# A change to a kernel

A Trainium2 kernel in Tile. Each change is traced through the code before it is run; then its result is given, and at the end why.

## The inputs

From the reference program:

~~~python
D_MODEL = 1024
BATCH = 1
SEQ = 256
DEPTH = 2
N_A_LAYERS = DEPTH // 2
N_B_LAYERS = DEPTH - N_A_LAYERS
N_DENSE_FFN = (DEPTH + 1) // 2
N_MOE_FFN = DEPTH // 2
RMS_EPS = 1e-6
ROPE_THETA = 500000.0
NEG_INF = -1e30
MLA_HEADS = 16
MLA_NOPE_DIM = 64
MLA_ROPE_DIM = 32
MLA_V_DIM = 64
MLA_Q_LORA = 384
MLA_KV_LORA = 256
MLA_QK_DIM = MLA_NOPE_DIM + MLA_ROPE_DIM
MLA_DOWN_DIM = MLA_Q_LORA + MLA_KV_LORA + MLA_ROPE_DIM
Q_BLOCK = 128
DSW_BRANCHES = ((128, 1), (512, 4), (2048, 16))
N_BR = len(DSW_BRANCHES)
DSW_HEADS = 16
DSW_HEAD_DIM = 64
DSW_ROT_DIM = DSW_HEAD_DIM // 4
DSW_WIDTH = DSW_HEADS * DSW_HEAD_DIM
DSW_BLOCK = 128
FFN_DIM = 2816
N_EXPERTS = 8
TOP_K = 2
EXPERT_DIM = 3584
kernel_name = "yoco_mla_dilated_moe_trunk"
_drawn_inputs = setup_inputs
def setup_inputs(seed: int = 0) -> dict:
    key = jax.random.key(seed)
    ks = iter(jax.random.split(key, 32))
    def w(shape, fan_in):
        return jax.random.normal(next(ks), shape, jnp.float32) * (fan_in ** -0.5)
    def gain(shape):
        return 1.0 + 0.05 * jax.random.normal(next(ks), shape, jnp.float32)
    x = jax.random.normal(next(ks), (BATCH, SEQ, D_MODEL), jnp.float32)
    offs = jax.random.randint(next(ks), (BATCH, 1), 0, 8192, dtype=jnp.int32)
    positions = offs + jnp.arange(SEQ, dtype=jnp.int32)[None, :]
    return {
        "x": x,
        "positions": positions,
        "norm_attn": gain((DEPTH, D_MODEL)),
        "norm_ffn": gain((DEPTH, D_MODEL)),
        "mla_w_down": w((N_A_LAYERS, D_MODEL, MLA_DOWN_DIM), D_MODEL),
        "mla_q_norm": gain((N_A_LAYERS, MLA_Q_LORA)),
        "mla_w_uq": w((N_A_LAYERS, MLA_Q_LORA, MLA_HEADS * MLA_QK_DIM), MLA_Q_LORA),
        "mla_kv_norm": gain((N_A_LAYERS, MLA_KV_LORA)),
        "mla_w_ukv": w((N_A_LAYERS, MLA_KV_LORA, MLA_HEADS * (MLA_NOPE_DIM + MLA_V_DIM)), MLA_KV_LORA),
        "mla_w_o": w((N_A_LAYERS, MLA_HEADS * MLA_V_DIM, D_MODEL), MLA_HEADS * MLA_V_DIM),
        "dsw_kv_norm": gain((D_MODEL,)),
        "dsw_w_kv": w((D_MODEL, 2 * N_BR * DSW_WIDTH), D_MODEL),
        "dsw_w_q": w((N_B_LAYERS, D_MODEL, N_BR * DSW_WIDTH), D_MODEL),
        "dsw_w_o": w((N_B_LAYERS, DSW_WIDTH, D_MODEL), DSW_WIDTH),
        "ffn_w_gate": w((N_DENSE_FFN, D_MODEL, FFN_DIM), D_MODEL),
        "ffn_w_up": w((N_DENSE_FFN, D_MODEL, FFN_DIM), D_MODEL),
        "ffn_w_down": w((N_DENSE_FFN, FFN_DIM, D_MODEL), FFN_DIM),
        "moe_router": w((N_MOE_FFN, D_MODEL, N_EXPERTS), D_MODEL),
        "moe_w_gate": w((N_MOE_FFN, N_EXPERTS, D_MODEL, EXPERT_DIM), D_MODEL),
        "moe_w_up": w((N_MOE_FFN, N_EXPERTS, D_MODEL, EXPERT_DIM), D_MODEL),
        "moe_w_down": w((N_MOE_FFN, N_EXPERTS, EXPERT_DIM, D_MODEL), EXPERT_DIM),
        "final_norm": gain((D_MODEL,)),
    }
def setup_inputs(seed=0):
    import zlib
    import numpy as np
    out = dict(_drawn_inputs(seed))
    spreads = {}
    factors = {}
    for name, (base, spread) in spreads.items():
        noise = np.random.default_rng([zlib.crc32(name.encode()), seed]).standard_normal(out[name].shape)
        drawn = base * np.exp(spread * noise) if base else spread * noise
        out[name] = __import__('jax').numpy.asarray(drawn.astype(out[name].dtype))
    for name, factor in factors.items():
        out[name] = (out[name] * factor).astype(out[name].dtype)
    return out
~~~

## The kernel

This version passes the check below. Parts that the changes do not touch are left out, as marked.

~~~python
import math
from collections import deque
from contextlib import ExitStack
import numpy as np
import concourse.bass as bass
import concourse.bacc as bacc
import concourse.tile as tile
from concourse import mybir
F32 = mybir.dt.float32
F32R = mybir.dt.float32r
BF16 = mybir.dt.bfloat16
I32 = mybir.dt.int32
AF = mybir.ActivationFunctionType
OP = mybir.AluOpType
AX = mybir.AxisListType
PSUM = bass.MemoryType.PSUM
P = 128
T = 256
NT = T // P
D = 1024
KD = D // P
EPS = 1e-6
THETA = 500000.0
NEG = -1e30
MLA_H, NOPE, ROPE, VD = 16, 64, 32, 64
QL, KVL = 384, 256
BR = ((128, 1), (512, 4), (2048, 16))
NBR, DH, HD, ROT = 3, 16, 64, 16
DK = T + P
FFN = 2816
FCH = [512] * 5 + [256]
FK = FFN // P
NE, ED = 8, 3584
EC = ED // 512
C_ID = 0
C_IOTA = 128
C_TIE = C_IOTA + 128
C_FREQ = C_TIE + 64
C_ROW = C_FREQ + 2
C_N = C_ROW + 1
HALVES = (slice(0, 512), slice(512, 1024))
def _constants():
    c = np.zeros((P, C_N), np.float32)
    i = np.arange(P)
    c[:, C_ID:C_ID + P] = np.eye(P)
    m = np.zeros((P, T + NT * DK), np.float32)
    m[:, P:T] = np.where(i[None] <= i[:, None], 0.0, NEG)
    tok = 4 * (np.arange(T) % 64) + np.arange(T) // 64
    for tt in range(NT):
        q = tok[tt * P:(tt + 1) * P]
        key = np.concatenate([np.tile(tok, (P, 1)), np.tile(q.reshape(2, 64).repeat(64, 0), (1, 2))], 1)
        br = np.zeros((P, DK), int)
        br[:64, T:], br[64:, T:] = np.repeat([1, 2], 64), np.repeat([2, 1], 64)
        window, dil = np.array(BR)[br].transpose(2, 0, 1)
        dist = q[:, None] - key
        ok = (dist >= 0) & (dist <= window) & (dist % dil == 0)
        m[:, T + tt * DK:T + (tt + 1) * DK] = np.where(ok, 0.0, NEG)
    c[:, C_IOTA:C_IOTA + P] = i[None]
    c[:, C_ROW] = i
    e = np.arange(NE)
    c[:, C_TIE:C_TIE + 64] = np.where(e[None] < e[:, None], 0.0, np.finfo(np.float32).tiny).reshape(1, 64)
    for j, (half, groups) in enumerate(((ROPE // 2, (0, ROPE // 2)), (ROT // 2, (0,)))):
        f = np.power(np.float32(THETA), -np.arange(half, dtype=np.float32) * np.float32(1.0 / half))
        for s in range(0, P, 64):
            for g in groups:
                c[s + g:s + g + half, C_FREQ + j] = -f
                c[s + 32 + g:s + 32 + g + half, C_FREQ + j] = f
    return c, m
RS, PS = 2048, 1024
RAW, RAW_MORE, HL = 5, 6, 5
WARM = 16
FTAIL = 4
class Stream:
    def __init__(self, nc):
        self.nc = nc
        self.tiles, self.pieces = [], []
        self.free = deque()
        self.raw, self.left = {}, {}
        self.n_dma = self.n_split = self.n_taken = 0
        self.ready = deque()
        self.halves = None
    def add(self, src, ks, n):
        i = len(self.tiles)
        self.tiles.append((src, sum(ks) * n))
        at = 0
        for k in ks:
            self.pieces.append((i, at, k, n))
            at += k * n
        self.left[i] = len(ks)
    def add_raw(self, pool, n, tag="raw"):
        self.free.extend([(pool, tag)] * n)
        self.load()
    def load(self):
        while self.n_dma < len(self.tiles) and self.free:
            src, n = self.tiles[self.n_dma]
            pool = self.free.popleft()
            t = pool[0].tile([P, RS], F32, name="raw", tag=pool[1])
            self.nc.sync.dma_start(t[:, :n], src)
            self.raw[self.n_dma] = (t, pool)
            self.n_dma += 1
    def split(self):
        if self.n_split >= len(self.pieces):
            return False
        i, at, k, n = self.pieces[self.n_split]
        if i not in self.raw:
            return False
        t, pool = self.raw[i]
        s = k * n
        wh = self.halves.tile([P, PS], F32R, name="wh")
        wl = self.halves.tile([P, PS], F32R, name="wl")
        self.nc.scalar.copy(wh[:, :s], t[:, at:at + s])
        self.nc.vector.tensor_sub(wl[:, :s], t[:, at:at + s], wh[:, :s].bitcast(F32))
        self.ready.append((wh, wl))
        self.n_split += 1
        self.left[i] -= 1
        if not self.left[i]:
            del self.raw[i]
            self.free.append(pool)
            self.load()
        return True
    def take(self):
        self.n_taken += 1
        while self.n_split < self.n_taken + HL - 2 and self.split():
            pass
        _, _, k, n = self.pieces[self.n_taken - 1]
        wh, wl = self.ready.popleft()
        return wh[:, :k * n].rearrange("p (k n) -> p k n", k=k), wl[:, :k * n].rearrange("p (k n) -> p k n", k=k), k
def rest_of_experts(nc, tc, a, h, x, over, psum, sb, ident):
    V, A, PE = nc.vector, nc.scalar, nc.tensor
    xT = sb.tile([P, KD, T], F32, name="xT")
    for tt in range(NT):
        for j in range(2):
            b = psum.tile([P, 512], F32, name="b4", tag="b4")
            for k in range(4):
                PE.transpose(b[:, k * P:(k + 1) * P], x[:, tt, (4 * j + k) * P:(4 * j + k + 1) * P], ident)
            V.tensor_copy(xT[:, 4 * j:4 * j + 4, tt * P:(tt + 1) * P], b.rearrange("p (k t) -> p k t", k=4))
    for e in range(NE):
        with tc.For_i(0, EC) as c:
            w = {}
            for nm in ("moe_gate", "moe_up", "moe_down"):
                w[nm] = sb.tile([P, 2, RS], F32, name=nm)
                nc.sync.dma_start(w[nm], a[nm][e, bass.ds(c, 1)].rearrange("c t p n -> p (c t) n"))
                w[nm] = w[nm].rearrange("p t n -> p (t n)")
            for tt in range(NT):
                ps = []
                for i, nm in enumerate(("moe_gate", "moe_up")):
                    b = psum.tile([P, 512], F32, name=f"b{i}", tag=f"b{i}")
                    for k in range(KD):
                        PE.matmul(b, xT[:, k, tt * P:(tt + 1) * P], w[nm][:, k * 512:(k + 1) * 512], start=k == 0, stop=k == KD - 1)
                    ps.append(b)
                sg = sb.tile([P, 512], F32, name="sg")
                A.activation(sg, ps[0], AF.Silu)
                V.tensor_mul(sg, ps[1], sg)
                b = psum.tile([P, 512], F32, name="b2", tag="b2")
                for k in range(4):
                    PE.transpose(b[:, k * P:(k + 1) * P], sg[:, k * P:(k + 1) * P], ident)
                hT = sb.tile([P, 512], F32, name="hT")
                A.copy(hT, b)
                for n in range(2):
                    b = psum.tile([P, 512], F32, name="b3", tag="b3")
                    for k in range(4):
                        PE.matmul(b, hT[:, k * P:(k + 1) * P], w["moe_down"][:, (4 * n + k) * 512:(4 * n + k + 1) * 512],
                                  start=k == 0, stop=k == 3)
                    y = h[:, tt, n * 512:(n + 1) * 512]
                    V.scalar_tensor_tensor(y, b, over[:, tt, e:e + 1], y, op0=OP.mult, op1=OP.add)
def build(nc, tc, ctx, a, out):
    def pool(stack, name, bufs=1, space=None):
        kw = {} if space is None else {"space": space}
        return stack.enter_context(tc.tile_pool(name=name, bufs=bufs, reuse_waits="tile", **kw))
    const = pool(ctx, "const")
    psum = pool(ctx, "psum", 1, PSUM)
    state = pool(ctx, "state")
    gains = pool(ctx, "gains")
    tiny = pool(ctx, "tiny", 3)
    V, A, G, PE = nc.vector, nc.scalar, nc.gpsimd, nc.tensor
    S = Stream(nc)
    def add_tiles(w, n):
        per, m = w.shape[2] // n, PS // n
        for t in range(w.shape[0]):
            S.add(w[t], [min(m, per - i) for i in range(0, per, m)], n)
    w = a["w_down_q"]
    for i in range(2):
        S.add(w[0, :, i * 2 * QL:(i + 1) * 2 * QL], [2], QL)
    add_tiles(w[1:], QL)
    add_tiles(a["w_down_kv"], 288)
    for g in range(4):
        add_tiles(a["w_uq"][g:g + 1], 384)
# ... lines 188 to 190 left out
    for n in FCH:
        for w in ("ffn_gate", "ffn_up"):
            add_tiles(a[w][t:t + KD * n // RS], n)
        t += KD * n // RS
    add_tiles(a["ffn_down"], D)
    for g in range(8):
# ... lines 197 to 200 left out
    for i, (e, c) in enumerate(order):
        add_tiles(a["moe_gate"][e, c], 512)
        add_tiles(a["moe_up"][e, c], 512)
        if i:
            add_tiles(a["moe_down"][order[i - 1]], 512)
    w = a["moe_down"][order[-1]]
    add_tiles(w[:1], 512)
    for i in range(2):
        S.add(w[1, :, i * D:(i + 1) * D], [2], 512)
    raw = pool(ctx, "raw", RAW)
    S.halves = pool(ctx, "halves", HL)
    late = pool(ctx, "raw_late", 2)
    xt_pool = pool(ctx, "xt", 1)
    mla = ExitStack()
    mw = pool(mla, "mla_work")
    h = state.tile([P, NT, D], F32, name="h")
    xs = a["x"].rearrange("(t p) d -> p t d", p=P)
    cst = const.tile([P, C_N], F32, name="cst")
    def gain(name, pl=None, tag=None):
        src = a["gain_" + name]
        t = gains.tile([P, D], F32, name="gain") if pl is None else pl.tile([P, src.shape[0]], F32, name=tag or "gain_" + name)
        n = src.shape[0]
        nc.sync.dma_start(t[:, :n], bass.AP(tensor=src.tensor, offset=src.offset, ap=[[0, P], [1, n]]))
        return t
    nc.sync.dma_start(h[:, 0], xs[:, 0])
    nc.sync.dma_start(cst[:, :P], a["cst"][:, :P])
    gT = mw.tile([P, KD], F32, name="gT")
    nc.sync.dma_start(gT, a["gains_T"][:, :KD])
    gT2 = const.tile([P, 2, KD], F32, name="gT2")
    S.add_raw(raw, 2)
    nc.sync.dma_start(h[:, 1], xs[:, 1])
    nc.sync.dma_start(cst[:, P:], a["cst"][:, P:])
    S.add_raw(raw, 1)
    def positions(j, work):
        t = work.tile([P, T], I32, name="pos")
        src = a["positions"]
        nc.sync.dma_start(t, bass.AP(tensor=src.tensor, offset=src.offset + j * T, ap=[[0, P], [1, T]]))
        return t
    pos = positions(0, mw)
    nc.sync.dma_start(gT2.rearrange("p g k -> p (g k)"), a["gains_T"][:, KD:])
    S.add_raw(raw, RAW - 3)
    rt = const.tile([P, KD, 2 * NE], F32R, name="rt")
    ident = cst[:, C_ID:C_ID + P]
    iota = cst[:, C_IOTA:C_IOTA + P]
    half = const.tile([P, 2], F32, name="half")
    V.memset(half, -0.5)
    def bank(i, w=512):
        return psum.tile([P, 512], F32, name=f"b{i}", tag=f"b{i}")
    def mm3(o, xh, xl, wh, wl, start, stop):
        PE.matmul(o, xl, wh, start=start, stop=False)
        PE.matmul(o, xh, wh, start=False, stop=False)
        PE.matmul(o, xh, wl, start=False, stop=stop)
    def split_to(hi, lo, src):
        return A.copy(hi, src), V.tensor_sub(lo, src, hi.bitcast(F32))
    def rms(src, n, junk, eps):
        ssq = tiny.tile([P, 1], F32, name="ssq")
        A.activation(junk, src, AF.Square, accum_out=ssq)
        ms = tiny.tile([P, 1], F32, name="ms")
        V.tensor_scalar(ms, ssq, 1.0 / n, eps, op0=OP.mult, op1=OP.add)
        r = tiny.tile([P, 1], F32, name="r")
        G.tensor_tensor(r, ms, half[:, :1], op=OP.pow)
        return r
    def scaled(o, src, r, g):
        V.scalar_tensor_tensor(o, src, r, g, op0=OP.mult, op1=OP.mult)
    def to_halves(x, hi, lo, tt, classes=1):
        n = P // classes
        if classes == 1:
            hi, lo = (t[:, :, tt * n:(tt + 1) * n] for t in (hi, lo))
        else:
            hi, lo = (t.rearrange("p k (c i) -> p k c i", c=classes)[..., tt * n:(tt + 1) * n] for t in (hi, lo))
            x = x.rearrange("p k (i c) -> p k c i", c=classes)
        return split_to(hi, lo, x)
    def to_T(src, xh, xl, tt, banks):
        for j, b in enumerate(banks):
            for k in range(4):
                PE.transpose(b[:, k * P:(k + 1) * P], src[:, (4 * j + k) * P:(4 * j + k + 1) * P], ident)
            ks = slice(4 * j, 4 * j + 4)
            to_halves(b.rearrange("p (k t) -> p k t", k=4), xh[:, ks], xl[:, ks], tt)
    def mean(ssq):
        ms = tiny.tile([P, 1], F32, name="ms")
        V.scalar_tensor_tensor(ms, ssq[:, :1], EPS, ssq[:, 1:], op0=OP.add, op1=OP.add)
        return ms
    def root(ms):
        r = tiny.tile([P, 1], F32, name="r")
        G.tensor_tensor(r, ms, half[:, :1], op=OP.pow)
        return r
    def square_of_h(tt, n, junk, ssq):
        A.activation(junk, h[:, tt, HALVES[n]], AF.Square, scale=1.0 / 32, accum_out=ssq[:, n:n + 1])
    def mean_of_h(tt, junks):
        ssq = tiny.tile([P, 2], F32, name="ssq2")
        for n, junk in enumerate(junks):
            square_of_h(tt, n, junk, ssq)
        return mean(ssq)
    def rms_of_h(tt, junk):
        return root(mean_of_h(tt, [junk[:, cols] for cols in HALVES]))
    def norm_T(g, dst, banks):
        with tc.high_priority():
            xn = xt_pool.tile([P, NT, D], F32, name="xn", tag="o")
            for tt in range(NT):
                r = rms_of_h(tt, xn[:, tt])
                for cols in HALVES:
                    scaled(xn[:, tt, cols], h[:, tt, cols], r, g[:, cols])
                to_T(xn[:, tt], *dst, tt, [bank(b) for b in banks[tt]])
    def gained_T(gains, banks, classes=1):
        x = xt_pool.tile([P, NT, KD, P], F32, name="xn", tag="o")
        parts = []
        with tc.high_priority():
            for tt in range(NT):
                for j, b in enumerate(banks[tt]):
                    b = bank(b)
                    for k in range(4):
                        PE.transpose(b[:, k * P:(k + 1) * P], h[:, tt, (4 * j + k) * P:(4 * j + k + 1) * P], ident)
                    parts.append((tt, slice(4 * j, 4 * j + 4), b.rearrange("p (k t) -> p k t", k=4)))
        after = ()
        for g, dst in gains:
            with ExitStack() as order:
                if after:
                    for i in after:
                        order.enter_context(tc.issue_after(i.ins))
                else:
                    order.enter_context(tc.high_priority())
                for tt, ks, b in parts:
                    V.tensor_mul(x[:, tt, ks], b, g[:, ks, None].to_broadcast([P, 4, P]))
                    after = to_halves(x[:, tt, ks], *(d[:, ks] for d in dst), tt, classes)
    def xt(name):
        return tuple(xt_pool.tile([P, KD, T], F32R, name=f"{name}{s}", tag=f"xa{s}") for s in "hl")
    def natural(x, k, tt):
        return x[:, k, tt * P:(tt + 1) * P]
    def of_halves(x, k, tt):
        return natural(x[k // 4], k % 4, tt)
    def proj(outs, xh, xl, kk, n, step=None, of=natural):
        c = 0
        while c < kk:
            wh, wl, k = S.take()
            for tt in range(NT):
                for i in range(k):
                    mm3(outs[tt][:, :n], of(xh, c + i, tt), of(xl, c + i, tt), wh[:, i], wl[:, i], c + i == 0, c + i == kk - 1)
            c += k
            if step:
                step()
    def proj_T(banks, xh, xl, kk, n, step=None, taken=()):
        c, m = 0, n // P
        taken = deque(taken)
        while c < kk:
            wh, wl, k = taken.popleft() if taken else S.take()
            for j in range(m):
                o = banks[j // 2][:, j % 2 * T:j % 2 * T + T]
# ... lines 348 to 357 left out
    def out_proj(oh, ol, kk, banks, tail, step):
        ws = []
        for c in range(kk):
            step(c)
            wh, wl, _ = S.take()
            ws.append((c, wh, wl))
            if c < kk - tail:
                out_mm(oh, ol, kk, banks, ws, range(NT))
                ws = []
        for tt in range(NT):
            for n in range(2):
                out_mm(oh, ol, kk, banks, ws, [tt], [n])
                with tc.high_priority():
                    V.tensor_add(h[:, tt, n * 512:(n + 1) * 512], banks[tt][n], h[:, tt, n * 512:(n + 1) * 512])
    def out_mm(oh, ol, kk, banks, ws, tts, ns=range(2)):
        for c, wh, wl in ws:
            for tt in tts:
                for n in ns:
                    mm3(banks[tt][n], oh[:, c, tt * P:(tt + 1) * P], ol[:, c, tt * P:(tt + 1) * P],
                        wh[:, 0, n * 512:(n + 1) * 512], wl[:, 0, n * 512:(n + 1) * 512], c == 0, c == kk - 1)
    bg = deque()
    def run(n=1):
        while bg and n > 0:
            bg.popleft()()
            n -= 1
    def swapped(o, src):
        for r in range(0, P, 32):
            A.copy(o[r:r + 32], src[r ^ 32:(r ^ 32) + 32])
    zero = mw.tile([P, 512], BF16, name="zero")
    V.memset(zero, 0.0)
    b = bank(7)
    for _ in range(WARM):
        PE.matmul(b, zero[:, :P], zero, start=True, stop=True)
    x0 = xt("x0")
    gained_T([(gT, x0)], ((4, 5), (6, 7)))
    junk = mw.tile([P, 512], F32, name="junk")
    r0, eps0 = [], []
    for tt in range(NT):
        ms = mean_of_h(tt, [junk, junk])
        eps0.append(mw.tile([P, 1], F32, name=f"eps{tt}"))
        V.tensor_scalar(eps0[tt], ms, EPS, None, op0=OP.mult)
        r0.append(root(ms))
    g_lora = gain("lora", mw)
    causal = mw.tile([P, T], F32, name="causal")
    nc.sync.dma_start(causal, a["masks"][:, :T])
    def angles(j, pos, co, si, work):
        ang = work.tile([P, T], F32, name="ang")
        ki = work.tile([P, T], I32, name="ki")
        kf = work.tile([P, T], F32, name="kf")
        V.tensor_copy(ang, pos)
        V.tensor_scalar(ang, ang, cst[:, C_FREQ + j:C_FREQ + j + 1], None, op0=OP.mult)
        V.tensor_scalar(ki, ang, 1.0 / (2 * math.pi), None, op0=OP.mult)
        V.tensor_copy(kf, ki)
        for part in (6.28125, 1.93500518798828125e-3, 3.01991598195675e-07):
            V.scalar_tensor_tensor(ang, kf, -part, ang, op0=OP.mult, op1=OP.add)
        V.tensor_scalar(ang, ang, 3.1415925, -3.1415925, op0=OP.min, op1=OP.max)
        V.tensor_scalar(co, ang, -1.0, None, op0=OP.mult)
        V.tensor_max(co, co, ang)
        V.tensor_scalar(co, co, -1.0, math.pi / 2, op0=OP.mult, op1=OP.add)
        A.activation(si, ang, AF.Sin)
        A.activation(co, co, AF.Sin)
    acos = mw.tile([P, T], F32, name="acos")
    asin = mw.tile([P, T], F32, name="asin")
    krp = mw.tile([P, NT, P], F32, name="krp")
    G.memset(krp, 0.0)
    kT2 = [mw.tile([P, 4, T], F32, name=f"kT{i}") for i in range(2)]
    cT = late.tile([P, RS], F32R, name="raw").rearrange("p (k t) -> p k t", k=KD)
    cqT = cT[:, :3], cT[:, 3:6]
    cT = late.tile([P, RS], F32R, name="raw").rearrange("p (k t) -> p k t", k=KD)
    ckvT = cT[:, :2], cT[:, 2:4]
    bq = [bank(0), bank(1)]
    proj(bq, *x0, KD, QL)
    angles(0, pos, acos, asin, mw)
    bkv = [bank(2), bank(3)]
    def lora(src, n, g, dst, b, tt):
        cn = mw.tile([P, QL], F32, name="cn", bufs=2)
        with tc.high_priority():
            r = rms(src, n, cn[:, :n], eps0[tt])
            scaled(cn[:, :n], src, r, g)
        return lambda: lora_T(cn, n, dst, b, tt)
    def lora_T(cn, n, dst, b, tt):
        k = n // P
        with tc.high_priority():
            for i in range(k):
                PE.transpose(b[:, i * P:(i + 1) * P], cn[:, i * P:(i + 1) * P], ident)
            split_to(dst[0][:, :, tt * P:(tt + 1) * P], dst[1][:, :, tt * P:(tt + 1) * P],
                     b[:, :n].rearrange("p (k t) -> p k t", k=k))
# ... lines 445 to 449 left out
    for tt in range(NT):
        later.append(lora(bkv[tt][:, :KVL], KVL, g_lora[:, QL:QL + KVL], ckvT, bank(4 + tt), tt))
        src = bkv[tt][:, KVL:KVL + ROPE].rearrange("p (s d) -> p s d", s=2)
        for at in (0, 64 + ROPE // 2):
# ... lines 454 to 456 left out
    def mla_turned(dsts, src):
        t = mw.tile([P, T], F32, name="turn", bufs=2)
        u = mw.tile([P, T], F32, name="turnu", bufs=2)
        swapped(u, src)
        V.tensor_mul(t, src, acos)
        V.tensor_mul(u, u, asin)
        for rows, dst in zip((slice(0, 64), slice(64, P)), dsts):
            V.tensor_add(dst, *(x[rows, None].to_broadcast([64, dst.shape[1], T]) for x in (t, u)))
    def keys_turned():
        b = bank(5)
        for tt in range(NT):
            PE.transpose(b[:, tt * P:(tt + 1) * P], krp[:, tt], ident)
        mla_turned([kT2[0][64:, j::2] for j in range(2)], b[:, :T])
        G.tensor_copy(kT2[1][64:], kT2[0][64:])
    bg.append(keys_turned)
    pj = [0]
    def next_bank():
        pj[0] = (pj[0] + 1) % 4
        return bank((0, 1, 2, 4)[pj[0]])
    oTh, oTl = (mw.tile([P, KD, T], F32R, name=f"oT{s}") for s in "hl")
    mla_scale = 1.0 / math.sqrt(NOPE + ROPE)
    qTs, kTs, vs = {}, {}, {}
    def softmax(pt, src, mask, scale, neg, sm):
        V.tensor_tensor_reduce(pt, src, mask, scale=-scale, scalar=1e30, op0=OP.add, op1=OP.min, accum_out=neg)
        A.activation(pt, pt, AF.Exp, bias=neg, scale=-1.0, accum_out=sm)
    def mla_pair(hg, pr):
        c = {}
        def scores():
# ... lines 485 to 491 left out
            neg = mw.tile([P, 4], F32, name="neg", bufs=4)
            sm = mw.tile([P, 4], F32, name="sm", bufs=4)
            pt = mw.tile([P, 2, 384], F32, name="pt", bufs=2)
            for s in range(2):
                for qt in range(NT):
                    n = (qt + 1) * P
                    m = causal[:, P:] if qt == 0 else causal
                    i = 2 * s + qt
                    softmax(pt[:, s, qt * P:qt * P + n], b[s][:, qt * P:qt * P + n], m, mla_scale,
                            neg[:, i:i + 1], sm[:, i:i + 1])
            c["pt"], c["sm"] = pt, sm
        def norm():
            rc = mw.tile([P, 4], F32, name="rc", bufs=4)
            V.reciprocal(rc, c["sm"])
            for s in range(2):
                for qt in range(NT):
                    n = (qt + 1) * P
                    i = 2 * s + qt
                    x = c["pt"][:, s, qt * P:qt * P + n]
                    V.tensor_scalar(x, x, rc[:, i:i + 1], None, op0=OP.mult)
        def trans(s):
            def go():
                b = bank(5)
                pt = c["pt"]
                for i, at in enumerate((0, 1, 2)):
                    PE.transpose(b[:, i * P:(i + 1) * P], pt[:, s, at * P:(at + 1) * P], ident)
                pT = mw.tile([P, 384], F32, name="pT", bufs=3)
                (A.copy if s else V.tensor_copy)(pT, b[:, :384])
                c[s] = pT
            return go
        def av():
            b = bank(3)
            for kt in range(NT):
                for s in range(2):
                    v = vs[hg][:, kt, 2 * pr + s]
                    if kt == 0:
                        PE.matmul(b[64 * s:64 * s + 64, :T], v, c[s][:, :T], start=True, stop=False)
                    else:
                        PE.matmul(b[64 * s:64 * s + 64, P:T], v, c[s][:, T:], start=False, stop=True)
            split_to(oTh[:, 2 * hg + pr], oTl[:, 2 * hg + pr], b[:, :T])
        return [scores, norm, trans(0), trans(1), av]
    def interleave(x, y, lag):
        o = []
        for i in range(max(len(x), len(y) + lag)):
            if i < len(x):
                o.append(x[i])
            if 0 <= i - lag < len(y):
                o.append(y[i - lag])
        return o
    for hg in range(4):
        qb = [next_bank(), next_bank()]
        proj_T(qb, *cqT, 3, 384)
        qTs[hg] = mw.tile([P, 4, T], F32, name="qT", bufs=2)
# ... lines 545 to 551 left out
        for tt in range(NT):
# ... lines 553 to 556 left out
        vs[hg] = mw.tile([P, NT, 4, VD], F32, name="v", bufs=2)
# ... lines 558 to 564 left out
    last = 5
    out_proj(oTh, oTl, KD, [[bank(0), bank(1)], [bank(2), bank(4)]], KD - last, lambda c: run(99 if c >= last else 2))
    mla.close()
    ffn = ExitStack()
    fw = pool(ffn, "ffn_work")
    g_ffn0 = gain("ffn0")
    x1 = xt("x1")
    norm_T(g_ffn0, x1, ((3, 5), (6, 7)))
    fT = tuple(fw.tile([P, FK, T], F32R, name=f"fT{s}") for s in "hl")
    turns = gains.tile([P, D], F32, name="gain")
# ... lines 575 to 577 left out
    for n in FCH:
        for i in range(2):
            b = [bank(2 * i), bank(2 * i + 1)][:n // 256 if f0 else 2]
            if f0:
                proj_T(b, *x1, KD, n, run)
            else:
                proj(b, *x1, KD, n, run)
            if not i:
                sg = []
                for j, t in enumerate(b):
                    sg.append(fw.tile([P, 512], F32, name=f"sg{j}"))
                    A.activation(sg[j], t, AF.Silu)
        hb = []
        for j, t in enumerate(b):
            hb.append(fw.tile([P, 512], F32, name=f"hb{j}", bufs=2))
            V.tensor_mul(hb[j], t, sg[j])
            if f0:
                k = slice(f0 + 2 * j, f0 + 2 * j + 2)
                split_to(fT[0][:, k], fT[1][:, k], hb[j].rearrange("p (k t) -> p k t", k=2))
        if not f0:
            bg.extend(lambda tt=tt, hb=hb: to_T(hb[tt], fT[0], fT[1], tt, [bank(4 + tt)]) for tt in range(NT))
            bg.append(lambda: angles(1, pos, dcos, dsin, fw))
        f0 += n // P
    out_proj(*fT, FK, [[bank(6), bank(7)], [bank(0), bank(1)]], FTAIL, lambda c: run())
    ffn.close()
    dsw = ExitStack()
    dx = pool(dsw, "dsw_x")
    xq = tuple(late.tile([P, RS], F32R, name="raw").rearrange("p (k t) -> p k t", k=KD) for _ in "hl")
    masks = dx.tile([P, NT * DK], F32, name="masks")
    nc.sync.dma_start(masks, a["masks"][:, T:])
    router = dx.tile([P, KD, NE], F32, name="router")
    nc.sync.dma_start(router.rearrange("p k e -> p (k e)"), a["router"])
    xkv = xt("xkv")
    gained_T([(gT2[:, 0], xkv), (gT2[:, 1], xq)], ((4, 5), (2, 3)), 4)
    rcol = dx.tile([P, NT], F32, name="rcol")
    rs = []
    for tt in range(NT):
        rs.append(dx.tile([P, P], F32, name=f"rs{tt}"))
        r = root(mean_of_h(tt, [bank(6), bank(7)]))
        V.tensor_copy(rs[tt], r.to_broadcast([P, P]))
    def factors():
        b = bank(3)
        for tt in range(NT):
            PE.matmul(b[:, :T].rearrange("p (c i) -> p c i", c=4)[..., tt * 32:tt * 32 + 32], rs[tt],
                      ident.rearrange("p (i c) -> p c i", c=4), start=True, stop=True)
        row = dx.tile([P, T], F32, name="row")
        V.tensor_copy(row, b[:, :T])
        for t in (dcos, dsin):
            V.tensor_mul(t, t, row)
        for tt in range(NT):
            PE.transpose(b[:, T + tt * P:T + (tt + 1) * P], row[:, tt * P:(tt + 1) * P], ident)
        V.tensor_copy(rcol, b[:, T:].rearrange("p (t n) -> p t n", t=NT)[:, :, 0])
    bg.append(factors)
    bg.append(lambda: split_to(rt[:, :, :NE], rt[:, :, NE:], router))
    dw = pool(dsw, "dsw_attn")
    oT = xt_pool.tile([P, KD, T], F32, name="oT1", tag="o")
    dsw_scale = 1.0 / math.sqrt(HD)
    rot = [0, 3]
    def rb():
        rot[0] ^= 1
        return bank(3 + rot[0])
    def next4():
        rot[1] = (rot[1] + 1) % 4
        return bank((0, 1, 2, 5)[rot[1]])
    def turned(nm, b0, b1):
        t = dw.tile([P, NBR, T], F32, name=f"d{nm}T", bufs=2)
        u = dw.tile([P, NBR, T], F32, name="dsw", bufs=2)
        parts = ((slice(0, 2), b0.rearrange("p (j t) -> p j t", j=2)), (slice(2, 3), b1[:, None, :T]))
        for js, b in parts:
            swapped(u[:, js], b)
            V.tensor_mul(t[:, js], b, dcos[:, None].to_broadcast([P, b.shape[1], T]))
        V.tensor_mul(u, u, dsin[:, None].to_broadcast([P, NBR, T]))
        V.tensor_add(t, t, u)
        hi, lo = (dw.tile([P, T], F32R, name=f"d{nm}T{x}", bufs=2) for x in "hl")
        split_to(hi, lo, t[:, 0])
        return t, hi, lo
    def dsw_pair(g):
        c = {"pt": {}, "pT": {}}
        qT, kT, v = qTs[g], kTs[g], vs[g]
        def scores(qt):
            def go():
                b = [bank(3), bank(4)] if g == 7 and qt else [bank(6), bank(7)]
                q = slice(qt * P, (qt + 1) * P)
                for n, (i, j) in enumerate(((2, 1), (1, 1), (1, 2))):
# ... lines 662 to 671 left out
                neg = dw.tile([P, 2], F32, name="neg", bufs=4)
                sm = dw.tile([P, 2], F32, name="sm", bufs=4)
                for s in range(2):
                    pt = dw.tile([P, DK], F32, name="dpt", bufs=6)
                    softmax(pt, b[s][:, :DK], masks[:, qt * DK:(qt + 1) * DK], dsw_scale, neg[:, s:s + 1], sm[:, s:s + 1])
                    c["pt"][qt, s] = pt
                rc = dw.tile([P, 2], F32, name="rc", bufs=4)
# ... lines 679 to 683 left out
        def trans(qt, s):
            def go():
                if s not in c["pT"]:
                    c["pT"][s] = dw.tile([P, 3, NT, P], F32, name="dpT", bufs=3)
                b = rb()
                for i in range(3):
                    PE.transpose(b[:, i * P:(i + 1) * P], c["pt"][qt, s][:, i * P:(i + 1) * P], ident)
                (A.copy if s else V.tensor_copy)(c["pT"][s][:, :, qt], b[:, :DK].rearrange("p (k q) -> p k q", k=3))
            return go
        def av():
            b = rb()
            rows = [slice(64 * s, 64 * s + 64) for s in range(2)]
            pT = c["pT"]
            for kt in range(NT):
                for s in range(2):
                    PE.matmul(b[rows[s], :T], v[:, kt, 0, s], pT[s][:, kt].rearrange("p a q -> p (a q)"), start=kt == 0, stop=False)
            for k in range(4):
                for s in range(2):
                    PE.matmul(b[rows[s], 64 * k:64 * k + 64], v[:, k // 2, 1 + k % 2, s], pT[s][:, 2, k // 2, rows[k % 2]],
                              start=False, stop=k == 3)
            A.copy(oT[:, g].rearrange("p (i c) -> p c i", c=4), b[:, :T].rearrange("p (c i) -> p c i", c=4))
        return [scores(0), scores(1), trans(0, 0), trans(0, 1), trans(1, 0), trans(1, 1), av]
    qTs, kTs, vs = {}, {}, {}
    for g in range(8):
        for nm, x, dsts in (("k", xkv, kTs), ("q", xq, qTs)):
            b = [next4(), next4()]
            proj_T(b, *x, KD, 384, run)
            dsts[g] = turned(nm, *b)
        b = [next4(), next4()]
        proj(b, *xkv, KD, 384, run)
        vs[g] = dw.tile([P, NT, 3, 2, HD], F32, name="dv", bufs=2)
        for tt in range(NT):
            t, f = vs[g][:, tt], b[tt][:, :384].rearrange("p (b s d) -> p b s d", b=NBR, s=2)
            r = rcol[:, tt:tt + 1]
            V.tensor_scalar(t[:64, :2], f[:64, :2], r[:64], None, op0=OP.mult)
            V.tensor_scalar(t[64:, ::2], f[64:, :2], r[64:], None, op0=OP.mult)
            A.activation(t[64:, 1], f[:64, 2], AF.Copy, scale=r[:64])
            A.activation(t[:64, 2], f[64:, 2], AF.Copy, scale=r[64:])
        bg.extend(dsw_pair(g))
    S.add_raw(late, 2)
    oTh, oTl = xt("oT")
    def step(c):
        if c >= last:
            run(99)
        split_to(oTh[:, c], oTl[:, c], oT[:, c])
        run(2)
    out_proj(oTh, oTl, KD, [[bank(0), bank(1)], [bank(2), bank(5)]], KD - last, step)
    dsw.close()
    moe = ExitStack()
    g_ffn1 = gain("ffn1")
    ms = pool(moe, "moe_state")
    work = ExitStack()
    S.add_raw(pool(work, "raw_more", RAW_MORE), RAW_MORE)
    mo = pool(work, "moe_work")
    for x in "hl":
        S.add_raw(xt_pool, 1, f"xa{x}")
    comb = ms.tile([P, NT, NE], F32, name="comb")
    over = ms.tile([P, NT, NE], F32, name="over")
    posx = ms.tile([P, NT, NE], F32, name="posx")
    most = ms.tile([P, 1], I32, name="most")
    early = mo.tile([P, 2 * P], F32, name="oh")
    trib, oneb = (early[:, i * 64:(i + 1) * 64].bitcast(BF16) for i in range(2))
    V.tensor_scalar(trib, iota, cst[:, C_ROW:C_ROW + 1], None, op0=OP.is_gt)
    V.memset(oneb, 1.0)
    rw = pool(work, "route")
    tie = cst[:, C_TIE:C_TIE + 64].rearrange("p (e j) -> p e j", e=NE)
    xnT = tuple([mo.tile([P, 4, T], F32R, name=f"xg{s}", bufs=2) for _ in range(2)] for s in "hl")
    xr = xt_pool.tile([P, NT, D], F32, name="xr", tag="o")
    lg = rw.tile([P, NT, NE], F32, name="lg")
    sel = rw.tile([P, NT, NE], F32, name="sel")
    selb = rw.tile([P, NT, NE], BF16, name="selb")
    urgent = tc.high_priority()
    urgent.__enter__()
    for tt in range(NT):
        r = rms_of_h(tt, xr[:, tt])
        for cols in HALVES:
            scaled(xr[:, tt, cols], h[:, tt, cols], r, g_ffn1[:, cols])
    for tt in range(NT):
        for j in range(2):
            to_T(xr[:, tt, j * 512:(j + 1) * 512], xnT[0][j], xnT[1][j], tt, [bank(((3, 4), (6, 7))[tt][j])])
        b = bank((5, 3)[tt])
        for k in range(KD):
# ... lines 766 to 769 left out
        rank = rw.tile([P, NE], F32, name="rank")
# ... lines 771 to 785 left out
    mf = rw.tile([P, 1], F32, name="mf")
# ... lines 787 to 789 left out
    def weights_of_experts():
        m1 = rw.tile([P, NT], F32, name="m1")
        V.tensor_reduce(m1, lg, axis=AX.X, op=OP.max)
        ex = rw.tile([P, NT, NE], F32, name="ex")
# ... lines 794 to 796 left out
        den = rw.tile([P, NT], F32, name="den")
        V.tensor_reduce(den, ex, axis=AX.X, op=OP.add)
        V.reciprocal(den, den)
        V.tensor_mul(comb, ex, den[:, :, None].to_broadcast([P, NT, NE]))
        V.tensor_scalar(over, posx, P - 0.5, None, op0=OP.is_gt)
        V.tensor_mul(over, over, comb)
    xg, ohT = {}, {}
    def slots(e):
        oh = mo.tile([P, NT * P], F32R, name="oh").rearrange("p (t s) -> p t s", t=NT)
        for tt in range(NT):
            V.tensor_scalar(oh[:, tt], iota, posx[:, tt, e:e + 1], None, op0=OP.is_equal)
        return oh
    def slots_T(e, oh):
        b = bank(4)
        for tt in range(NT):
            PE.transpose(b[:, tt * P:(tt + 1) * P], oh[:, tt].bitcast(F32), ident)
        ohT[e] = mo.tile([P, T], F32R, name="ohT", bufs=2)
        A.copy(ohT[e], b[:, :T])
    def gather(e, oh):
        xg[e] = [mo.tile([P, KD, P], F32R, name=f"xg{s}", bufs=2) for s in "hl"]
        for j in range(2):
            b = bank(4 + j)
            for i in range(4):
                for tt in range(NT):
                    PE.matmul(b[:, i * P:(i + 1) * P], xr[:, tt, (4 * j + i) * P:(4 * j + i + 1) * P], oh[:, tt].bitcast(F32),
                              start=tt == 0, stop=tt == NT - 1)
            split_to(xg[e][0][:, 4 * j:4 * j + 4], xg[e][1][:, 4 * j:4 * j + 4], b.rearrange("p (k s) -> p k s", k=4))
    def scatter(e, n, src, last):
        if last:
            ye = mo.tile([P, 2, 512], F32R, name="xgh", bufs=2)
        else:
            ye = gains.tile([P, 2, 512], F32R, name="gain")
        x, _ = split_to(ye[:, 0], ye[:, 1], src)
        if last:
            with tc.issue_after(x.ins):
                final_half(0)
        for tt in range(NT):
            b = bank(4 + tt)
            for i in range(2):
                PE.matmul(b, ohT[e][:, tt * P:(tt + 1) * P], ye[:, i], start=i == 0, stop=i == 1)
            x = h[:, tt, HALVES[n]]
            V.scalar_tensor_tensor(x, b, comb[:, tt, e:e + 1], x, op0=OP.mult, op1=OP.add)
    def hidden_T(e, c):
        if (e, c) == order[-1]:
            return tuple(mo.tile([P, KD, P], F32R, name=f"xg{s}", bufs=2)[:, :4] for s in "hl")
        if c and c % 2 == 0:
            t = gains.tile([P, 2, 4, P], F32R, name="gain")
            return t[:, 0], t[:, 1]
        return tuple(mo.tile([P, 4, P], F32R, name=f"hT{s}") for s in "hl")
    def half_proj(b, x):
        c = 0
        while c < KD:
            wh, wl, k = S.take()
            for i in range(k):
                mm3(b, x[0][:, c], x[1][:, c], wh[:, i], wl[:, i], c == 0, c == KD - 1)
                c += 1
    fin = {}
    def final_half(n):
        if not fin:
            mine = [x for x in S.free if x[0] in (raw, late)]
            for nm in ("gain", "o", "junk"):
                pl, tag = mine.pop(0)
                fin[nm] = pl.tile([P, RS], F32, name="raw", tag=tag).rearrange("p (t d) -> p t d", t=NT)
            src = a["gain_final"]
            nc.sync.dma_start(fin["gain"][:, 0], bass.AP(tensor=src.tensor, offset=src.offset, ap=[[0, P], [1, D]]))
            fin["ssq"] = ms.tile([P, NT, 2], F32, name="fin_ssq")
        for tt in range(NT):
            square_of_h(tt, n, fin["junk"][:, tt, HALVES[n]], fin["ssq"][:, tt])
            (V if n else G).tensor_mul(fin["o"][:, tt, HALVES[n]], h[:, tt, HALVES[n]], fin["gain"][:, 0, HALVES[n]])
    def down(e, c, hT, bb, then=int):
        for n in range(2):
            if n:
                then()
            for kt in range(0, 4, 2):
                wh, wl, _ = S.take()
                for i in range(2):
                    mm3(bb[n], hT[0][:, kt + i], hT[1][:, kt + i], wh[:, i], wl[:, i], c + kt + i == 0, c == EC - 1 and kt + i == 3)
            if c == EC - 1:
                bg.append(lambda n=n: scatter(e, n, bb[n], e == NE - 1 and n))
                if e == NE - 1:
                    run(99)
    gb = [bank(0), bank(1)]
    proj(gb, *xnT, KD, 512, of=of_halves)
    gh = [mo.tile([P, NT, 512], F32R, name=f"xg{s}", bufs=2) for s in "hl"]
    for tt in range(NT):
# ... lines 882 to 885 left out
    for tt in range(NT):
# ... lines 887 to 891 left out
    for e in range(NE):
        for c in range(EC):
# ... lines 894 to 896 left out
            sg = mo.tile([P, 512], F32, name="msg", bufs=1)
# ... lines 898 to 901 left out
            V.tensor_mul(sg, ub, sg)
            if (e, c) == (0, 2):
                weights_of_experts()
            def turn():
                b = bank(3)
                for i in range(4):
                    PE.transpose(b[:, i * P:(i + 1) * P], sg[:, i * P:(i + 1) * P], ident)
                split_to(hT[0], hT[1], b.rearrange("p (k t) -> p k t", k=4))
            hT = hidden_T(e, c)
            if prev:
                if prev[1] == 0:
                    bbs[prev[0]] = [bank(6), bank(7)]
                down(*prev, bbs[prev[0]], turn)
            else:
                turn()
            prev = (e, c, hT)
            if c == 3 and e + 1 < NE:
                oh = slots(e + 1)
                gather(e + 1, oh)
                slots_T(e + 1, oh)
    down(*prev, bbs[prev[0]])
    work.close()
    many = nc.values_load(most[0:1, 0:1], min_val=0, max_val=T)
    with tc.If(many > P):
        rest = ExitStack()
        rest_of_experts(nc, tc, a, h, xr, over, psum, pool(rest, "rest"), ident)
        rest.close()
        final_half(0)
    final_half(1)
    moe.close()
    od = out.rearrange("(t p) d -> p t d", p=P)
    for tt in range(NT):
        r = root(mean(fin["ssq"][:, tt]))
        x, y = (fin["o"][:, tt, cols] for cols in HALVES)
        A.activation(x, x, AF.Copy, scale=r)
        A.dma_start(od[:, tt, HALVES[0]], x)
        V.tensor_scalar(y, y, r, None, op0=OP.mult)
        nc.sync.dma_start(od[:, tt, HALVES[1]], y)
def _rows(w, n, per):
    kk, nn = w.shape
    return w.reshape(kk // P // per, per, P, nn // n, n).transpose(3, 0, 2, 1, 4).reshape(nn // n, kk // P // per, P, per * n)
def _inputs(x, positions, norm_attn, norm_ffn, mla_w_down, mla_q_norm, mla_w_uq, mla_kv_norm, mla_w_ukv, mla_w_o,
            dsw_kv_norm, dsw_w_kv, dsw_w_q, dsw_w_o, ffn_w_gate, ffn_w_up, ffn_w_down, moe_router, moe_w_gate,
            moe_w_up, moe_w_down, final_norm):
    n = {}
    n["x"] = x[0]
    n["positions"] = np.stack([positions.reshape(T), positions.reshape(64, 4).T.reshape(T)])
    n["cst"], n["masks"] = _constants()
    n["gains_T"] = np.concatenate([g.reshape(KD, P).T for g in (norm_attn[0], dsw_kv_norm, norm_attn[1])], 1)
    n["gain_ffn0"], n["gain_ffn1"] = norm_ffn[0], norm_ffn[1]
    n["gain_lora"] = np.concatenate([mla_q_norm[0], mla_kv_norm[0]])
# ... lines 953 to 964 left out
    n["dsw_wo"] = _rows(dsw_w_o[0], D, 2)[0]
    for nm, w in (("ffn_gate", ffn_w_gate[0]), ("ffn_up", ffn_w_up[0])):
        cuts = np.cumsum([0] + FCH)
        n[nm] = np.concatenate([_rows(w[:, lo:hi], hi - lo, RS // (hi - lo))[0] for lo, hi in zip(cuts, cuts[1:])])
    n["ffn_down"] = _rows(ffn_w_down[0], D, 2)[0]
    turned = np.concatenate([np.arange(ROT // 2), np.arange(ROT, 40), np.arange(ROT // 2, ROT), np.arange(40, HD)])
    def heads(w, cols=slice(None)):
        w = w.reshape(D, NBR, 8, 2, HD)[..., cols].transpose(0, 2, 1, 3, 4).reshape(D, NBR * DH * HD)
        return _rows(w, 384, 4)
    kv = dsw_w_kv.reshape(D, 2, NBR * DH * HD)
    n["dsw_k"], n["dsw_v"], n["dsw_q"] = heads(kv[:, 0], turned), heads(kv[:, 1]), heads(dsw_w_q[0], turned)
    for nm, w in (("moe_gate", moe_w_gate), ("moe_up", moe_w_up)):
        n[nm] = np.stack([_rows(w[0, e], 512, 4) for e in range(NE)])
    n["moe_down"] = moe_w_down[0].reshape(NE, EC, 4, P, 2, 512).transpose(0, 1, 4, 3, 2, 5).reshape(NE, EC, 2, P, RS)
    return n
def kernel(**inputs):
    from concourse.bass_utils import run_bass_kernel_spmd
    arrays = {k: np.ascontiguousarray(v) for k, v in _inputs(**{k: np.asarray(v) for k, v in inputs.items()}).items()}
    nc = bacc.Bacc("TRN2", target_bir_lowering=False, num_devices=1)
    aps = {k: nc.dram_tensor(k, v.shape, mybir.dt.from_np(v.dtype), kind="ExternalInput").ap() for k, v in arrays.items()}
    out = nc.dram_tensor("out", (T, D), F32, kind="ExternalOutput").ap()
    with tile.TileContext(nc) as tc, ExitStack() as ctx:
        build(nc, tc, ctx, aps, out)
    r = run_bass_kernel_spmd(nc, [arrays], core_ids=[0])
    return r.results[0]["out"].reshape(1, T, D)
~~~

## The check

Each version is built for the chip and then run in the instruction-level simulator with its race detector on. The run must end, and the outputs must be finite and agree with the reference within bounds. A version can fail by a data race, a semaphore race, a deadlock, NaN or inf, wrong values, a read of memory that it has not written, or a refusal by the build. The simulator fills memory that was never written with NaN and refuses most reads of bytes that still belong to an earlier tile. Tile gives a tile its slot at its first write; tiles of one tag take their slots in the order in which the code first writes them, while other ready work may be reordered; a deadlock over slots is found when the kernel is built.

## Change 1, to the kernel above

~~~diff
--- before.py
+++ after.py
@@ -67,7 +67,7 @@
                 c[s + 32 + g:s + 32 + g + half, C_FREQ + j] = f
     return c, m
 RS, PS = 2048, 1024
-RAW, RAW_MORE, HL = 5, 6, 5
+RAW, RAW_MORE, HL = 6, (1, 4), 5
 WARM = 16
 FTAIL = 4
 class Stream:
@@ -125,7 +125,7 @@
         _, _, k, n = self.pieces[self.n_taken - 1]
         wh, wl = self.ready.popleft()
         return wh[:, :k * n].rearrange("p (k n) -> p k n", k=k), wl[:, :k * n].rearrange("p (k n) -> p k n", k=k), k
-def rest_of_experts(nc, tc, a, h, x, over, psum, sb, ident):
+def rest_of_experts(nc, tc, a, h, x, over, psum, sb, raw, ident):
     V, A, PE = nc.vector, nc.scalar, nc.tensor
     xT = sb.tile([P, KD, T], F32, name="xT")
     for tt in range(NT):
@@ -138,15 +138,17 @@
         with tc.For_i(0, EC) as c:
             w = {}
             for nm in ("moe_gate", "moe_up", "moe_down"):
-                w[nm] = sb.tile([P, 2, RS], F32, name=nm)
-                nc.sync.dma_start(w[nm], a[nm][e, bass.ds(c, 1)].rearrange("c t p n -> p (c t) n"))
-                w[nm] = w[nm].rearrange("p t n -> p (t n)")
+                src = a[nm][e, bass.ds(c, 1)].rearrange("c t p n -> p (c t) n")
+                w[nm] = [raw.tile([P, RS], F32, name="raw") for _ in range(2)]
+                for t in range(2):
+                    nc.sync.dma_start(w[nm][t], src[:, t])
             for tt in range(NT):
                 ps = []
                 for i, nm in enumerate(("moe_gate", "moe_up")):
                     b = psum.tile([P, 512], F32, name=f"b{i}", tag=f"b{i}")
                     for k in range(KD):
-                        PE.matmul(b, xT[:, k, tt * P:(tt + 1) * P], w[nm][:, k * 512:(k + 1) * 512], start=k == 0, stop=k == KD - 1)
+                        PE.matmul(b, xT[:, k, tt * P:(tt + 1) * P], w[nm][k // 4][:, k % 4 * 512:k % 4 * 512 + 512],
+                                  start=k == 0, stop=k == KD - 1)
                     ps.append(b)
                 sg = sb.tile([P, 512], F32, name="sg")
                 A.activation(sg, ps[0], AF.Silu)
@@ -159,7 +161,7 @@
                 for n in range(2):
                     b = psum.tile([P, 512], F32, name="b3", tag="b3")
                     for k in range(4):
-                        PE.matmul(b, hT[:, k * P:(k + 1) * P], w["moe_down"][:, (4 * n + k) * 512:(4 * n + k + 1) * 512],
+                        PE.matmul(b, hT[:, k * P:(k + 1) * P], w["moe_down"][n][:, k * 512:(k + 1) * 512],
                                   start=k == 0, stop=k == 3)
                     y = h[:, tt, n * 512:(n + 1) * 512]
                     V.scalar_tensor_tensor(y, b, over[:, tt, e:e + 1], y, op0=OP.mult, op1=OP.add)
@@ -390,10 +392,9 @@
         PE.matmul(b, zero[:, :P], zero, start=True, stop=True)
     x0 = xt("x0")
     gained_T([(gT, x0)], ((4, 5), (6, 7)))
-    junk = mw.tile([P, 512], F32, name="junk")
     r0, eps0 = [], []
     for tt in range(NT):
-        ms = mean_of_h(tt, [junk, junk])
+        ms = mean_of_h(tt, [bank(2), bank(3)])
         eps0.append(mw.tile([P, 1], F32, name=f"eps{tt}"))
         V.tensor_scalar(eps0[tt], ms, EPS, None, op0=OP.mult)
         r0.append(root(ms))
@@ -600,6 +601,7 @@
         f0 += n // P
     out_proj(*fT, FK, [[bank(6), bank(7)], [bank(0), bank(1)]], FTAIL, lambda c: run())
     ffn.close()
+    S.add_raw(pool(ctx, "raw_dsw", RAW_MORE[0]), RAW_MORE[0])
     dsw = ExitStack()
     dx = pool(dsw, "dsw_x")
     xq = tuple(late.tile([P, RS], F32R, name="raw").rearrange("p (k t) -> p k t", k=KD) for _ in "hl")
@@ -733,7 +735,7 @@
     g_ffn1 = gain("ffn1")
     ms = pool(moe, "moe_state")
     work = ExitStack()
-    S.add_raw(pool(work, "raw_more", RAW_MORE), RAW_MORE)
+    S.add_raw(pool(work, "raw_more", RAW_MORE[1]), RAW_MORE[1])
     mo = pool(work, "moe_work")
     for x in "hl":
         S.add_raw(xt_pool, 1, f"xa{x}")
@@ -924,7 +926,7 @@
     many = nc.values_load(most[0:1, 0:1], min_val=0, max_val=T)
     with tc.If(many > P):
         rest = ExitStack()
-        rest_of_experts(nc, tc, a, h, xr, over, psum, pool(rest, "rest"), ident)
+        rest_of_experts(nc, tc, a, h, xr, over, psum, pool(rest, "rest"), raw, ident)
         rest.close()
         final_half(0)
     final_half(1)
~~~

### Trace

1. Hunks in order.
 - `RAW` 5→6; `RAW_MORE` 6→`(1, 4)`.
 - `rest_of_experts` takes `raw`; each 2×2048 weight tile becomes two `[P, RS]` tiles of tag "raw", and the gate, up and down matmul slices follow.
 - `junk` (2048 B) goes; `Square` writes banks 2 and 3.
 - A one-slot pool `raw_dsw` opens on `ctx` after `ffn.close()`.
 - `raw_more` has 4 slots; the call passes `raw`.

2. Do all uses of the constants match? `S.add_raw(raw, 2)`, `(raw, 1)`, `(raw, RAW - 3)` now give 2+1+3 = 6 entries for a pool of 6 slots. `RAW_MORE[0]` and `RAW_MORE[1]` replace both printed uses. At the end the stream owns 6+1+2+4+2 = 15 slots; before it was 5+2+6+2 = 15. No tuple reaches an arithmetic use in the printed lines.

3. Does the attention phase still fit? Per partition, with small tiles rounded to 32 B:
 - const 1920, `h` 8192, gains 4096, tiny 384: 14592.
 - raw 6×8192 = 49152, halves 2×5×4096 = 40960, late 16384, xt 3×8192 = 24576. Subtotal 145664.
 - `mla_work`: `gT` 32, `zero` 1024, `pos` 1024, eps 64, `g_lora` 2560, `causal` 1024, ang/ki/kf 3072, acos/asin 2048, `krp` 1024, `kT` 8192, `cn` 3072, turn/turnu 4096, `oT` 16384, neg/sm/rc 384, `pt` 6144, `pT` 4608, `qT` 8192, `v` 4096. Total 67040.
 - Sum 212704, against about 212,800 usable (about 208 KiB in the Trainium skill's SBUF accounting).

 It fits by only about 100 B, and would not with the 2048 B `junk`. Some lines of this phase are left out and could hold another tile, so this margin carries residual risk.

4. Later phases. The ffn work (`fT` 45056, sg 4096, hb 8192, trig tiles about 4 KiB) is below 67040. For dsw the base is 145664+8192 = 153856. `dsw_x` is 3072+256+32+1024+1024 = 5408. `dsw_attn` is 12288+6144+8192+384+9216+9216+6144 = 51584. Sum 210848, about 2,000 B under the limit; part of the pair's lines are left out. For moe, 153856+4×8192 = 186624 equals the former 137472+6×8192, so that phase does not grow. The rest pool now holds only `xT`, `sg`, `hT`: 12288 B, where 48 KiB of weights stood before.

5. Is a PSUM output legal for the `Square`? ScalarE writes fp32 `[128, 512]`, exactly one 2 KiB bank, and its accumulator output stays in SBUF `ssq2`. The Trainium skill's PSUM page allows 4-byte ScalarE writes. The input is `h` in SBUF. Nothing reads the written values.

6. Could banks 2 and 3 be in use? `gained_T` for `x0` takes 4–7, the warm matmuls 7, `bq` 0 and 1. `bkv = [bank(2), bank(3)]` comes afterwards under the same tags b2 and b3. Each trip makes new tiles: tt=0 writes b2 then b3, tt=1 writes both again, then `proj` writes them. Slots go in that code order, and none of those squares needs anything from `bkv`, so no cycle. A matmul group there opens with `start` true, so ScalarE's leftovers are overwritten; the engine's write leaves the accumulate bits alone. No printed read of the removed tile remains.

7. `raw_dsw` opens on `ctx` when `mla` and `ffn` are closed, and `dsw`, `moe`, `work` open and close above it, so nesting is last-in first-out. `add_raw` loads at once into bytes that ffn held. Could that DMA wait on work that waits on it? Its writers must wait for the last reads of ffn tiles, namely `out_proj(*fT, ...)`. All weights of that projection were taken, hence loaded and split, by earlier lines. The wait has an end.

8. Slices in `rest_of_experts`. `src` is `[P, 2, RS]`; `src[:, t]` is `[P, 2048]`. For gate k=0 the old columns 0:512 are tile 0 columns 0:512; k=5 was 2560:3072, now tile 1 columns 512:1024; k=7 is tile 1 columns 1536:2048. For down, n=1, k=3, old 3584:4096 becomes tile 1 columns 1536:2048. Values are the same. Both halves are written by DMA before a read.

9. Which slots do these six tiles get? `name="raw"` without a tag shares tag "raw", as `late.tile([P, RS], F32R, name="raw")` relies on. The pool `raw` is on `ctx`, so still open after `work.close()`. But `final_half(0)` already ran inside `scatter(..., last)`: three entries with `x[0] in (raw, late)` became `gain`, `o` and `junk`, alive until after the `If`. `late` has 2 slots, so 1 to 3 of `raw`'s 6 slots are held. Do six weight tiles need six slots?

10. Worst case, three slots left. gate0, gate1 and up0 load; up1 waits.
 - tt=0 gate matmuls fill b0, `Silu` drains b0 into `sg`; that frees b0.
 - tt=1 gate matmuls into b0 are ready without any up tile, since only their own weights, `xT` and b0 are needed. After them gate0 and gate1 are released.
 - up1 and down0 load. tt=0 up completes in b1, the multiply frees b1, transposes go to b2, `hT` follows, and n=0 uses down0.
 - down1 waits on up0. tt=1 up matmuls need b1 only, already free, then release up0. down1 loads, n=1 of tt=0 runs, and tt=1 finishes.

 The code-order rule binds tiles of one tag, not the PE instructions of different tags, so the scheduler can move tt=1's gate work ahead of the blocked tt=0 work. No cycle closes, even at three slots. With four or five there is more slack.

11. Back edge: every weight tile's last read is inside the same trip, and the loop's barrier ends the trip. The held `fin` tiles occupy other slots, so the loop's DMAs do not overwrite `fin["o"]`. `final_half(0)` inside the `If` then recomputes half 0 from the updated `h` into the same tiles, and `final_half(1)` follows.

12. Stream order: pieces are unchanged; only slots shift. `final_half` needs three entries; 8 raw and late entries are free once the last piece is split, which the final `take` precedes. Slot cycling stays first-in first-out.

13. Weighing. The riskiest new access is the six weight tiles in `raw` beside the live `fin` tiles; the separate tags b0 and b1 let the tt=1 matmuls release slots, which closes the cycle question. Next is the narrow margin of step 3, opened by removing `junk`, with hidden lines as the doubt. A build refusal for space, then a slot deadlock, rank as the remaining ways to fail. The forecast is a pass.

Verdict before the run: it passes the check (chance of passing: 83 in 100).

### Result

The version deadlocked.

~~~text
DeadlockException: Deadlock detected!
Tile raw_15265 (needed by I-15253, BassTileLoopBlock from kernel.py::138) is waiting for a slot of tag 'raw' (without tag= or offset=, a tile's tag is its name) of pool 'raw' (bufs=6); only 3 of that tag's slots are held (by raw_15190, raw_15191, raw_15192), but this control-flow block can't start until as many are free as its body uses.
If the tiles on a line above must be live at the same time, raise bufs= for their tag or give some of them another tag.
  line 988, in kernel: with tile.TileContext(nc) as tc, ExitStack() as ctx:
~~~

## Trying a fix

The message says the loop at line 138 cannot start: its body needs more free slots of tag 'raw' in pool 'raw' than remain. Of `bufs=6`, three are held by raw_15190 to raw_15192, consecutive names that fit the three `fin` tiles which `final_half(0)` makes before the `If`. They live until the output. Each trip writes six tiles, two per weight, and the block must find all six slots free first; step 10's recycling inside a trip cannot help. The change set this off by moving the weights into `raw`. The repair must keep long-lived `fin` tiles out of `raw`. `late` (two slots) and `raw_dsw` (one) give exactly three, all on `ctx`; weights back in `rest` would bring back 48 KiB.

~~~diff
--- before.py
+++ after.py
@@ -602,5 +602,6 @@
     out_proj(*fT, FK, [[bank(6), bank(7)], [bank(0), bank(1)]], FTAIL, lambda c: run())
     ffn.close()
-    S.add_raw(pool(ctx, "raw_dsw", RAW_MORE[0]), RAW_MORE[0])
+    raw_dsw = pool(ctx, "raw_dsw", RAW_MORE[0])
+    S.add_raw(raw_dsw, RAW_MORE[0])
     dsw = ExitStack()
     dx = pool(dsw, "dsw_x")
@@ -856,5 +857,5 @@
     def final_half(n):
         if not fin:
-            mine = [x for x in S.free if x[0] in (raw, late)]
+            mine = [x for x in S.free if x[0] in (late, raw_dsw)]
             for nm in ("gain", "o", "junk"):
                 pl, tag = mine.pop(0)
~~~

After the last `take` every piece is split, so `S.free` holds both `late` entries and the `raw_dsw` entry, just enough for three pops. All six `raw` slots are then free for the loop once the stream's last readers finish. No pool grows. The new risk is an exact count: a missing entry would raise at `mine.pop(0)`. The older doubt is the narrow space margin with left-out lines. A pass is likely. Chance of passing: 86 in 100.

The patched version passed the check.

The pass confirms that the build can give the loop its slots once `fin` leaves `raw`. Whether the run took the branch `many > P`, and so ran the loop, is not printed, and the patched version was not run on a chip. The fault is cured with the change kept. "The repair must keep long-lived `fin` tiles out of `raw`" is too strong: by the message's rule, a body with at most three `raw` tiles would also fit. Given up is slack: `mine` now offers three entries for three pops, where it offered eight.

## Why change 1 failed

The rule that decides is the message's own: a control-flow block whose tiles of a tag are all first written in it can start only when as many of the tag's slots are free as its body uses, so tiles written before the block and still used after it count against it. Before change 1 the loop's weights were `sb.tile([P, 2, RS], F32, name=nm)`, each with its own tag in the `rest` pool, so live `fin` tiles could not compete with them.

On a chip. The build stops while the instructions are being ordered, so no program exists and nothing reaches a chip.

The trace in hindsight. Step 9 reached the right place: it counted 1 to 3 slots of `raw` held and asked whether six weight tiles need six slots. Step 10 answered wrongly. It let the trip begin with three slots, with "up1 waits" until the gate matmuls of tt=1 release some, where the count is taken before the block starts. By that count even one held slot is fatal, since the body asks for the whole pool.

Under the message's rule two printed facts give the answer: six `raw` tiles per trip against `RAW` = 6, and `fin` tiles, at least one of them in `raw`, still used by `final_half(1)`. Step 13 inherits the error, though it ranked a slot deadlock among the ways left to fail. Step 12's clause that the final `take` precedes the last split has the order reversed, since `take` splits ahead by `HL - 2` pieces; its count of entries stands. The itemised space sums of steps 3 and 4 recount correctly over the printed lines, and the patched version, which adds no slots, passed with them.

To carry over. When the body of a control-flow block shares a pool's tag with tiles written before the block, compare the slots that the body uses of that tag with those left by earlier tiles that are not used in the block and are still used after it. By the message's rule as many slots as the body uses must be free of such earlier tiles before the block starts, so reuse inside a trip does not help.
